# A change to a kernel

A Trainium2 kernel in raw Bass. Each change is traced through the code before it is run; then its result is given, and at the end why.

## The inputs

From the reference program:

~~~python
D_MODEL = 1024
BATCH = 1
SEQ = 256
DEPTH = 2
Q_BLOCK = 128
A_HEADS = 4
A_DH = 64
A_DV = 2 * A_DH
B_HEADS = 8
B_DH = 64
B_PATTERNS = ((128, 1), (512, 4), (2048, 16))
C_HEADS = 8
C_Q_RANK = 384
C_KV_RANK = 256
C_NOPE = 64
C_ROPE = 32
C_DV = 64
ROPE_THETA = 10000.0
N_BRANCHES = 3
BRANCH_WIDTH = A_HEADS * A_DV
MEM_TOKENS = 256
X_HEADS = 4
X_DH = 64
N_GROUPS = 4
EXPERTS_PER_GROUP = 8
N_EXPERTS = N_GROUPS * EXPERTS_PER_GROUP
TOP_K = 2
D_EXPERT = 512
EXPERT_BLOCK = 128
NORM_EPS = 1e-6
COL_SIZES = (A_HEADS * 2 * A_DH, A_HEADS * 2 * A_DH, A_HEADS * A_DV,
             B_HEADS * B_DH, B_HEADS * B_DH, B_HEADS * B_DH,
             C_Q_RANK, C_KV_RANK, C_ROPE, N_BRANCHES * D_MODEL)
IN_COLS = sum(COL_SIZES)
kernel_name = 'hybrid_gated_encoder_block'
_drawn_inputs = setup_inputs
def setup_inputs(seed: int = 0) -> dict:
    key = jax.random.key(seed)
    ks = jax.random.split(key, 32)
    f32 = jnp.float32
    def nrm(k, shape, scale):
        return jax.random.normal(k, shape, f32) * scale
    def gain(k, shape):
        return 1.0 + 0.05 * jax.random.normal(k, shape, f32)
    L, D = DEPTH, D_MODEL
    return {
        'x': nrm(ks[0], (BATCH, SEQ, D), 1.0),
        'mem': nrm(ks[1], (BATCH, MEM_TOKENS, D), 1.0),
        'positions': jnp.broadcast_to(jnp.arange(SEQ, dtype=jnp.int32), (BATCH, SEQ)),
        'mix_norm_g': gain(ks[2], (L, D)),
        'w_in': nrm(ks[3], (L, D, IN_COLS), D ** -0.5),
        'diff_lambda': nrm(ks[4], (L, 4, A_DH), 0.1),
        'diff_subln_g': gain(ks[5], (L, A_DV)),
        'mla_q_norm_g': gain(ks[6], (L, C_Q_RANK)),
        'w_uq': nrm(ks[7], (L, C_Q_RANK, C_HEADS * (C_NOPE + C_ROPE)), C_Q_RANK ** -0.5),
        'mla_kv_norm_g': gain(ks[8], (L, C_KV_RANK)),
        'w_ukv': nrm(ks[9], (L, C_KV_RANK, C_HEADS * (C_NOPE + C_DV)), C_KV_RANK ** -0.5),
        'w_branch': nrm(ks[10], (L, N_BRANCHES, BRANCH_WIDTH, D), BRANCH_WIDTH ** -0.5),
        'w_out': nrm(ks[11], (L, D, D), D ** -0.5),
        'cross_norm_g': gain(ks[12], (L, D)),
        'mem_norm_g': gain(ks[13], (L, D)),
        'w_xq': nrm(ks[14], (L, D, X_HEADS * X_DH), D ** -0.5),
        'w_xkv': nrm(ks[15], (L, D, 2 * X_HEADS * X_DH), D ** -0.5),
        'w_xo': nrm(ks[16], (L, X_HEADS * X_DH, D), (X_HEADS * X_DH) ** -0.5),
        'ffn_norm_g': gain(ks[17], (L, D)),
        'w_group': nrm(ks[18], (L, D, N_GROUPS), D ** -0.5),
        'b_group': nrm(ks[19], (L, N_GROUPS), 0.01),
        'w_router': nrm(ks[20], (L, D, N_EXPERTS), D ** -0.5),
        'b_router': nrm(ks[21], (L, N_EXPERTS), 0.01),
        'w1': nrm(ks[22], (L, N_EXPERTS, D, D_EXPERT), D ** -0.5),
        'w3': nrm(ks[23], (L, N_EXPERTS, D, D_EXPERT), D ** -0.5),
        'w2': nrm(ks[24], (L, N_EXPERTS, D_EXPERT, D), D_EXPERT ** -0.5),
        'final_norm_g': gain(ks[25], (D,)),
    }
def setup_inputs(seed=0):
    import zlib
    import numpy as np
    out = dict(_drawn_inputs(seed))
    spreads = {}
    factors = {'mla_q_norm_g': 3.007, 'mla_kv_norm_g': 2.775, 'cross_norm_g': 3.116, 'b_router': 2.749}
    for name, (base, spread) in spreads.items():
        noise = np.random.default_rng([zlib.crc32(name.encode()), seed]).standard_normal(out[name].shape)
        drawn = base * np.exp(spread * noise) if base else spread * noise
        out[name] = __import__('jax').numpy.asarray(drawn.astype(out[name].dtype))
    for name, factor in factors.items():
        out[name] = (out[name] * factor).astype(out[name].dtype)
    return out
~~~

## The kernel

This version passes the check below. Parts that the changes do not touch are left out, as marked.

~~~python
import math
from contextlib import ExitStack
import concourse.bass as bass
from concourse import mybir
F32 = mybir.dt.float32
I32 = mybir.dt.int32
U32 = mybir.dt.uint32
ALU = mybir.AluOpType
ACT = mybir.ActivationFunctionType
AX_X = mybir.AxisListType.X
P = 128
DEPTH, D, SEQ = 2, 1024, 256
KD = D // P
TT = SEQ // P
A_HEADS, A_DH, A_DV = 4, 64, 128
B_HEADS, B_DH = 8, 64
B_PATTERNS = ((128, 1), (512, 4), (2048, 16))
C_HEADS, C_NOPE, C_ROPE, C_DV = 8, 64, 32, 64
C_Q_RANK, C_KV_RANK = 384, 256
C_DH = C_NOPE + C_ROPE
ROPE_THETA = 10000.0
X_HEADS, X_DH = 4, 64
N_BRANCHES, WIDTH = 3, 512
N_GROUPS, PER_GROUP, N_EXPERTS, D_EXPERT = 4, 8, 32, 512
EPS = 1e-6
TWO_PI = (6.28125, 0.0019350051879882812, 3.0199159795e-07)
NORM_BANKS = (3, 4, 6, 7)
SUM_BANKS = (0, 1, 2, 5)
CROSS_BANKS = (0, 1, 3, 4)
END_BANKS = (5, 2, 0, 1)
ROW_BANKS = (5, 1)
TURN_BANKS = {(1, 0): ((3, 0), (4, 0), (6, 0), (7, 0)), (1, 1): ((0, 0), (2, 0), (0, 2), (2, 2)),
              (2, 0): ((6, 0), (7, 0), (0, 0), (5, 0)), (2, 1): ((1, 0), (7, 2), (0, 2), (5, 2))}
SETUP_ANGLES = 24
ROUTE_STEPS = 24
GROUP_COLS = 8
ROOT_STEPS, HALF_ROOT_STEPS = 10, 12
ROOT_START = 0x5F3759DF
FAR = -1e30
RING = 12
SLOT = 2048
CAP = 32
QUAD = 4
QUADS = N_EXPERTS // QUAD
PASSES = SEQ // CAP
NPB = 3
ROWS_IN, ROWS_OUT = SLOT // D_EXPERT, SLOT // D
CHECK = 4
MEM_SQUARES, MEM_ROOT, MEM_TURN, MEM_KEYS, MEM_VALUES = 2, 3, 5, 6, 7
OFF_AQ, OFF_AK, OFF_AV = 0, 512, 1024
OFF_BQ, OFF_BK, OFF_BV = 1536, 2048, 2560
OFF_CQ, OFF_CKR, OFF_GATE = 3072, 3712, 3744
C_ID, C_BEFORE, C_ONES, C_IOTA, C_GID, C_INV, C_LAM = 0, 128, 256, 384, 417, 449, 450
C_STRIP = 456
STRIP = SEQ + P
C_TURN = C_STRIP + B_HEADS * STRIP
N_CONST = C_TURN + 3 * P
def slopes(n):
    return [2.0 ** (-8.0 * i / n) for i in range(1, n + 1)]
def lam_init(layer):
    return 0.8 - 0.6 * math.exp(-0.3 * layer)
def shape_constants():
    import numpy as np
    c = np.zeros((P, N_CONST), np.float32)
    r = np.arange(P)
    c[:, C_ID:C_ID + P] = r[:, None] == r[None, :]
    c[:, C_BEFORE:C_BEFORE + P] = r[:, None] < r[None, :]
    c[:, C_ONES:C_ONES + P] = 1.0
    half, e = C_ROPE // 2, r % C_ROPE
    same = e[:, None] == e[None, :]
    swap = 1.0 * (e[:, None] == e[None, :] - half) - 1.0 * (e[:, None] == e[None, :] + half)
    strip = r[:, None] // C_ROPE == r[None, :] // C_ROPE
    c[:, C_TURN:] = np.concatenate([same, swap, swap * strip], axis=1)
    c[:, C_IOTA:C_IOTA + N_EXPERTS + 1] = np.arange(N_EXPERTS + 1)
    c[:, C_GID:C_GID + N_EXPERTS] = np.arange(N_EXPERTS) // PER_GROUP
    inv = np.float32(ROPE_THETA) ** (-np.arange(0, C_ROPE, 2, dtype=np.float32) / np.float32(C_ROPE))
    c[:, C_INV] = np.concatenate([inv, inv])[e]
    for layer in range(DEPTH):
        c[:, C_LAM + layer] = lam_init(layer)
        c[:, C_LAM + DEPTH + layer] = 1.0 - lam_init(layer)
    dist = np.abs(np.arange(STRIP)[None, :] - P - r[:, None])
    times = sum((dist % dil == 0) & (dist <= win // (2 * dil) * dil) for win, dil in B_PATTERNS)
    many = np.where(times > 0, np.log(np.maximum(times, 1)), FAR)
    for h, s in enumerate(slopes(B_HEADS)):
        c[:, C_STRIP + h * STRIP:C_STRIP + (h + 1) * STRIP] = many - s * dist
# ... lines 86 to 91 stand in the diff
EARLY_DOUBLES = ("aq", "ak", "av", "bq", "bk", "bv")
AQ, AK, AV, BQ, BK, BV = range(6)
GATES = [(_pair, _n) for _pair in range(4) for _n in range(N_BRANCHES)]
GATE_DOUBLES = [(2 * _i, 2 * _i + 1) for _i in range(6)]
T_BRANCH = {}
def gate_col(g):
    return OFF_GATE + GATES[g][1] * D + GATES[g][0] * 256
def add_double(low, high):
    DOUBLES.append(len(TURNS))
    TURNS.extend([("in", low), ("in", high), ("sums", 0), ("sums", 1)])
def add_gates(n):
    add_double(*[gate_col(g) for g in GATE_DOUBLES[n]])
def add_branches(pair):
    for n in range(N_BRANCHES):
        T_BRANCH[pair, n] = len(TURNS) + n // 2
    TURNS.extend([("branch01", pair), ("branch2", pair)])
for _at in (OFF_AQ, OFF_AK, OFF_AV, OFF_BQ, OFF_BK):
    add_double(_at, _at + 256)
T_C = len(TURNS)
TURNS += [("in", OFF_CQ), ("in", OFF_CQ + 256), ("in_last", 3584)]
add_double(OFF_BV, OFF_BV + 256)
T_UQ = len(TURNS)
TURNS += [("uq", 0), ("uq", 384), ("ukv", 0)]
add_gates(0)
add_gates(1)
add_branches(0)
add_gates(2)
add_branches(1)
add_gates(3)
add_gates(4)
add_branches(2)
add_gates(5)
add_branches(3)
ND = len(DOUBLES)
NE = len(EARLY_DOUBLES)
DOUBLE_BANKS = [(0, 2, 1), (5, 3, 5), (2, 4, 2), (6, 7, 6), (0, 1, 0), (1, 0, 1),
                (0, 1, 0), (1, 0, 1), (5, 6, 5), (2, 3, 2), (4, 5, 4), (7, 2, 7)]
# ... lines 129 to 139 stand in the diff
TURNS += [("out", (_half, _kg)) for _half in range(2) for _kg in range(2)]
EXTRA = 10
AHEAD = [KD + i for i in range(7)] + [2 * KD, 2 * KD + 1, KD - 1]
AGAIN, AGAIN_AT = [KD - 2, KD - 1], [4, 5]
EMPTY = -(len(TURNS) - EXTRA - len(AGAIN)) % RING
Q_BASE = len(TURNS) - EXTRA - len(AGAIN)
PER_QUAD = 2 * KD + 2 * (D_EXPERT // P)
PER_LAYER = Q_BASE + QUADS * PER_QUAD + EMPTY
assert PER_QUAD % RING == 0 and PER_LAYER % RING == 0
CUT = len(TURNS) + RING
CUT_COLS = ((0, 512, 1), (512, 1024, 2), (1024, 2048, QUAD))
JOBS = [(n, T_C + i, 1, e) for i, (n, e) in enumerate([("c0", "dve"), ("c1", "dve"), ("c2", "dve")])]
JOBS += [("kr", None, 0, "dve"), ("cs", None, 0, "act"),
         ("cq0", T_UQ, 0, "act"), ("cqr", T_UQ, 1, "act"), ("cq1", T_UQ + 1, 1, "act"),
         ("ck0", T_UQ + 2, 0, "act"), ("cr", None, 0, "dve"), ("ck1", T_UQ + 2, 0, "dve"),
         ("as0", None, 0, "act"), ("as1", None, 0, "act"),
         ("cv0", T_UQ + 2, 0, "dve"), ("cv1", T_UQ + 2, 1, "dve")]
JOB_NAMES = [j[0] for j in JOBS]
FILL = {4: ["c0"], 6: ["c1"], 7: ["c2"], 8: ["kr", "cs"], 12: ["cq0"], 13: ["cqr", "cq1"], 14: ["ck0", "cr"],
        15: ["ck1", "as0", "as1"], 16: ["cv0"], 17: ["cv1"]}
HALF_FILL = {3: "c0", 5: "c1"}
assert JOB_NAMES == [n for i in sorted(FILL) for n in FILL[i]]
A0, B0, C0, X0, NI = 0, 8, 16, 24, 28
PRODUCED = X0 // 2 + NI - X0
OUTS = 14
SQUARES, SQUARES_AT = 12, {1: 0, 2: 4, 3: 8}
TURNED, TURNED_AT = 12, (0, 4, 8)
COPIES, COPIES_AT, COPIES_DVE = 10, (0, 2, 6), 8
END_ROOT_STEPS = 6
ROOTS = 4 * HALF_ROOT_STEPS + 2 * END_ROOT_STEPS
ROOTS_AT = {n: 2 * (n - 1) * HALF_ROOT_STEPS for n in (1, 2, 3)}
def unit(i):
    return divmod(i, 2) if i < X0 else (X0 // 2 + (i - X0) % 2, (i - X0) // 2)
LAG_T, LAG_PV, LAG_OUT = 2, 3, 4
def count_before(kind, n):
    return sum(kind(j) for j in JOBS[:n + 1])
def bass_hybrid_encoder(nc, x_in, mem_in, pos_in, mix_norm_g, w_in, diff_lambda, diff_subln_g, mla_q_norm_g,
                        w_uq, mla_kv_norm_g, w_ukv, w_branch, w_out, cross_norm_g, mem_norm_g, w_xq, w_xkv,
                        w_xo, ffn_norm_g, w_group, b_group, w_router, b_router, w1, w3, w2, final_norm_g,
                        consts, out):
    ctx = ExitStack()
    with ctx:
        def sb(name, shape, dt=F32):
            return ctx.enter_context(nc.sbuf_tensor(name, shape, dt))
        def sem(name):
            return ctx.enter_context(nc.semaphore(name))
        ring = sb("ring", [P, RING, SLOT])
        con = sb("con", [P, C_STRIP])
        shared = sb("shared", [P, B_HEADS * STRIP + 5 * SEQ])
        strips = shared[:, 0:B_HEADS * STRIP]
        cT = shared[:, B_HEADS * STRIP:].rearrange("p (c n) -> p c n", n=SEQ)
        x = sb("x", [P, TT, D])
        h = sb("h", [P, TT, D])
        hT = sb("hT", [P, KD, SEQ])
        gain = sb("gain", [P, D])
        q0 = sb("q0", [P, KD, SEQ])
        k0 = sb("k0", [P, 4, 2 * SEQ])
        v0 = sb("v0", [P, TT, 512])
        q1 = sb("q1", [P, 4, SEQ])
        k1 = sb("k1", [P, 4, 2 * SEQ])
        v1 = sb("v1", [P, TT, 512])
        kx_wide = sb("kx_wide", [P, 2, 4 * SEQ])
        kx = kx_wide[:, 0, 0:2 * SEQ].rearrange("p (a n) -> p a n", a=2)
        ka, kb = (k[:, 0:2, :].rearrange("p a (b n) -> p (a b) n", n=SEQ) for k in (k0, k1))
        vx = sb("vx", [P, TT, 256])
        prob = sb("prob", [P, NPB, 2, SEQ])
        probT = sb("probT", [P, 2, 2, TT, P])
        oa = sb("oa", [P, 4, SEQ])
        wide = kx_wide[:, 1, :].rearrange("p (a n) -> p a n", a=4)
        dist = sb("dist", [P, TT, SEQ])
        ropes = sb("ropes", [P, 2, SEQ])
        small = sb("small", [P, 64])
        flag = sb("flag", [P, 1], I32)
        gcol = sb("gcol", [P, DEPTH, 6])
        xcol = sb("xcol", [P, 2, KD])
        mcol = sb("mcol", [P, KD])
        mixcol = small[:, 28:28 + KD]
        lamt = sb("lamt", [P, DEPTH])
        stat = sb("stat", [P, 16])
        root = sb("root", [P, 2 * TT, 5])
# ... lines 220 to 226 left out
        before = con[:, C_BEFORE:C_BEFORE + P]
# ... lines 228 to 368 left out
        def double_out(n):
            if n in (AV, BV):
# ... lines 371 to 380 left out
        def double_bank(n, part):
            b = DOUBLE_BANKS[n][{"p1": 0, "p2": 0, "p6": 1, "p7": 1, "p4": 1, "q5": 2, "q3": 2}[part]]
            return bank[b][:, 0:SEQ].rearrange("p (c n) -> p c n", n=P)
        def double_spare(n):
            a = cT[:, 4, :] if n == NE else k1[:, 3, 0:SEQ] if n == BV else wide[:, 2 + n % 2, :]
# ... lines 386 to 674 left out
        def _(act):
# ... lines 676 to 749 left out
            def copy_double(l, n, parts=PARTS):
                c11, c21, c12, c22 = double_out(n)
                s = double_scale(n)
                for part in parts_of(n):
                    if part not in parts or part not in copies_of(n):
                        continue
                    wait_double_made(act, l, n, part)
                    b = double_bank(n, part)
                    if part == "p1":
                        last = nc.scalar.activation(c21, b, ACT.Copy, scale=s)
                    elif part == "p6":
                        last = nc.scalar.activation(c12, b, ACT.Copy, scale=-s)
                    elif part == "p2":
                        last = nc.scalar.activation(c11, b, ACT.Tanh if n >= NE else ACT.Copy, scale=s)
                    elif part == "p7":
                        last = nc.scalar.activation(c22, b, ACT.Copy, scale=-s)
                    else:
                        if l * ND + n >= 2:
                            act.wait_ge(double_joined, (l * ND + n - 2) * DOUBLE_JOINED + 3)
                        if n == NE + 1:
                            act.wait_ge(ca_normed, l * 6 + 6)
                        last = nc.scalar.activation(double_spare(n), b, ACT.Copy, scale=s)
                    last.then_inc(double_copied, 1)
# ... lines 773 to 800 left out
                nc.scalar.activation(yexp[:, 0:512], bank[6][:, :], ACT.Copy).then_inc(S["y_act"], 1)
            def load_mem():
                for t in range(TT):
                    act.dma_start(memx[:, t, :], mem_in[0, t * P:(t + 1) * P, :]).then_inc(mem_tile_in[t], 16)
            load_mem()
            act.dma_start(wxk, w_xkv[0, :, 0:256].rearrange("(k p) n -> p k n", p=P)).then_inc(first_wxk_in, 16)
            act.dma_start(x[:, :, :], x_in[0].rearrange("(t p) n -> p t n", p=P)).then_inc(x_in_s, 16)
            act.wait_ge(setup_pool, 1)
            nc.scalar.activation(small[:, 63:64], stat[:, 8:9], ACT.Square)
            mem_squares(0)
            mem_copies(0)
            first_squares()
            mem_row(0)
            for l in range(DEPTH):
                copy_hT(l)
                copy_double(l, 0)
                copy_double(l, 1)
                if l == 0:
                    act.wait_ge(setup_dve, SETUP_ANGLES)
                    nc.scalar.activation(ropes[:, 0, :], angles[:, 0, :], ACT.Sin)
                    nc.scalar.activation(ropes[:, 1, :], angles[:, 1, :], ACT.Sin)
                    nc.scalar.activation(small[:, 4:8], small[:, 0:4], ACT.Exp).then_inc(setup_act, 1)
                copy_double(l, 2)
                copy_double(l, 3)
                def exps(i):
                    pb, m = i % NPB, mx[:, i % NPB, :]
                    act.wait_ge(maxed, l * NI + (i + 1))
                    plain = i >= C0
                    t = unit(i)[1]
                    if X0 <= i:
                        act.wait_ge(root_step, root_done(l, 1, t))
                    if i >= NPB:
                        act.wait_ge(probs_turned, l * NI + (i - NPB + 1))
                    for j in range(2):
                        src = score_banks(i)[:, j, :] if plain else prob[:, pb, j, :]
                        last = nc.scalar.activation(prob[:, pb, j, :], src, ACT.Exp, bias=m[:, j:j + 1],
                                                    scale=rstd(t) if i >= X0 else 1.0, accum_out=sm[:, pb, j:j + 1])
                    last.then_inc(exped, 1)
                def copy_probsT(i):
                    act.wait_ge(probs_turned, l * NI + (i + 1))
                    u, b = unit(i)
                    n = 1 if i < B0 else 2
                    src = turn_bank(i)[:, 0:n * 256].rearrange("p (j c n) -> p j c n", c=TT, n=P)
                    if i < X0:
                        if i == 2:
                            wait_gain_used(act, l)
                        if u >= 2:
                            act.wait_ge(pv_done, l * PRODUCED + (u - 1))
                        dst = unit_probsT(u)[:, 0:n, :, b * P:(b + 1) * P]
                    else:
                        act.wait_ge(pv_done, l * PRODUCED + (X0 // 2 - 1 if i < X0 + 2 else X0 // 2 + i - X0 - 1))
                        dst = probT[:, i % 2, :, :, :]
                    nc.scalar.activation(dst, src, ACT.Copy).then_inc(probsT_copied, 1)
                for i in range(X0 + LAG_OUT):
                    if LAG_T <= i < X0 + LAG_T:
                        copy_probsT(i - LAG_T)
                    if i == 8:
                        wait_copied(act, l, "c2")
                        nc.scalar.activation(c_squares[2], cT[:, 4, :], ACT.Square).then_inc(ca_squared, 1)
                    if i < X0:
                        exps(i)
                    if i == 5:
                        wait_copied(act, l, "c0")
                        nc.scalar.activation(c_squares[0], cT[:, 0:2, :], ACT.Square).then_inc(ca_squared, 1)
                    if i == 7:
                        wait_copied(act, l, "c1")
                        nc.scalar.activation(c_squares[1], cT[:, 2:4, :], ACT.Square).then_inc(ca_squared, 1)
                    if i == 12:
                        act.wait_ge(out_copied, l * OUTS + 4)
                        act.wait_ge(ca_normed, l * 6 + 5)
                        nc.scalar.activation(wide[:, :, :], oa[:, :, :], ACT.Square).then_inc(ca_squared, 1)
                    for name in FILL.get(i, []):
                        if JOBS[JOB_NAMES.index(name)][3] == "act" and name != "cs":
                            if name == "cq0":
                                wait_copied(act, l, "cs")
                            job(l, name)
                    if i == 15:
                        wait_copied(act, l, "as1")
                        nc.scalar.activation(wide[:, :, :], wide[:, :, :], ACT.Exp, scale=-0.5).then_inc(ca_rstd, 1)
                    if i == 9:
# ... lines 881 to 886 stand in the diff
                        tanh_double(l, NE)
                tanh_double(l, NE + 1)
                copy_double(l, NE + 2)
                tanh_double(l, NE + 2)
                copy_double(l, NE + 3)
                copy_double(l, NE + 4, PARTS[:3])
                tanh_double(l, NE + 3)
                copy_double(l, NE + 4, PARTS[3:])
                tanh_double(l, NE + 4)
                copy_double(l, NE + 5)
                tanh_double(l, NE + 5)
                act.wait_ge(xcol_in, 48 + l * 32)
                def cross_queries(t):
                    act.wait_ge(xq_made, l * 2 + (t + 1))
                    nc.scalar.activation(q1[:, 0:2, t * P:(t + 1) * P], banks[:, t:2 * t + 2:t + 1, 0:P],
                                         ACT.Copy, scale=X_DH ** -0.5).then_inc(qx_copied, 1)
                half_squares(l, 1, 0, 0, h[:, 0, 0:512])
                half_squares(l, 1, 0, 1, h[:, 0, 512:1024])
                half_copies(l, 1, 0, 0)
                half_copies(l, 1, 0, 1)
                half_squares(l, 1, 1, 0, h[:, 1, 0:512])
                cross_queries(0)
                exps(X0)
                half_copies(l, 1, 1, 0)
                exps(X0 + 1)
                half_squares(l, 1, 1, 1, h[:, 1, 512:1024])
                half_copies(l, 1, 1, 1)
                copy_probsT(X0)
                cross_queries(1)
                copy_probsT(X0 + 1)
                exps(X0 + 2)
                exps(X0 + 3)
                copy_probsT(X0 + 2)
                copy_probsT(X0 + 3)
                act.wait_ge(hT_dve, l * COPIES_DVE + COPIES_AT[2])
                half_squares(l, 2, 0, 0, v0[:, 0, :])
                half_squares(l, 2, 0, 1, v0[:, 1, :])
                half_copies(l, 2, 0, 0)
                half_copies(l, 2, 0, 1)
                act.wait_ge(squared, l * SQUARES + SQUARES_AT[2] + 2)
                half_squares(l, 2, 1, 0, v0[:, 0, :])
                half_copies(l, 2, 1, 0)
                half_squares(l, 2, 1, 1, v0[:, 1, :])
                half_copies(l, 2, 1, 1)
                for t in range(TT):
                    act.wait_ge(gained, l * 4 + (2 * t + 2))
                    act.wait_ge(root_step, root_done(l, 2, t))
                    nc.scalar.activation(h[:, t, :], h[:, t, :], ACT.Copy, scale=rstd(t)).then_inc(h_made, 1)
                act.wait_ge(route_ask, l + 1)
                for t in range(TT):
                    nc.scalar.activation(small[:, 16 + 4 * t:20 + 4 * t], logit[:, t, 0:N_GROUPS], ACT.Exp,
                                         bias=small[:, 10 + t:11 + t], accum_out=small[:, 24 + 2 * t:25 + 2 * t])
                    nc.scalar.activation(small[:, 25 + 2 * t:26 + 2 * t], top[:, t, 2, 1:2], ACT.Exp,
                                         bias=small[:, 12 + t:13 + t]).then_inc(route_exp, 1)
                S = main_r
                first = bank[0][:, :].rearrange("p (c n) -> p c n", c=4)
                act.wait_ge(first_gathered, l + 1)
                nc.scalar.activation(xt[:, 0:2, :], bank[5][:, 0:2 * P].rearrange("p (c n) -> p c n", c=2), ACT.Copy).then_inc(first_xt, 1)
                act.wait_ge(S["gathered"], l * (2 * QUADS) + 1)
                nc.scalar.activation(xt[:, 2:4, :], first[:, 2:4, :], ACT.Copy).then_inc(S["xt_act"], 1)
                for q in range(QUADS):
                    if q == 1 and l < DEPTH - 1:
                        act.wait_ge(slot_free, done_at(l, 0, 2 * KD - 1))
                        load_mem()
                    if q == MEM_SQUARES and l < DEPTH - 1:
                        mem_squares(l + 1)
                    if q == MEM_TURN and l < DEPTH - 1:
                        mem_copies(l + 1)
                    if q == MEM_KEYS and l < DEPTH - 1:
                        mem_row(l + 1)
                    if q == CHECK:
                        act.wait_ge(placed, l + 1)
                        plain(act)
                        over = act.value_load(flag[0:1, 0:1], min_val=0, max_val=1)
                        with act.If(over > 0):
                            with act.Fori(0, PASSES - 1) as p:
                                with act.Fori(0, QUADS) as mq:
                                    rd = act.snap(more) + p * QUADS + mq
                                    experts_round(more_r, lambda e: e.wait_ge(more_free, rd * PER_QUAD + (RING + KD)),
                                                  rd, False, True)
# ... lines 967 to 992 left out
        def _(dve):
# ... lines 994 to 1210 left out
            def join_double(l, n):
# ... lines 1212 to 1214 left out
                wait_double_copied(dve, l, n, "p6")
                nc.vector.tensor_tensor(c12, c12, c21, ALU.subtract).then_inc(double_joined, 1)
                wait_double_copied(dve, l, n, "p7")
                nc.vector.tensor_tensor(c22, c22, c21, ALU.subtract).then_inc(double_joined, 1)
                wait_double_copied(dve, l, n, "q5")
                dve.wait_ge(double_joined, done + 2)
                nc.vector.tensor_tensor(c22, c22, double_spare(n), ALU.add).then_inc(double_joined, 1)
                wait_double_made(dve, l, n, "p4")
                nc.vector.scalar_tensor_tensor(c21, double_bank(n, "p4"), s, c21, ALU.mult, ALU.add).then_inc(double_joined, 1)
                wait_double_made(dve, l, n, "q3")
                nc.vector.scalar_tensor_tensor(c12, double_bank(n, "q3"), s, c12, ALU.mult, ALU.add).then_inc(double_joined, 1)
# ... lines 1226 to 1350 left out
            for l in range(DEPTH):
# ... lines 1352 to 1370 left out
                for i in range(X0 + LAG_OUT + 1):
                    if i == 3:
                        join_double(l, BK)
                    if i == 12:
                        join_double(l, BV)
# ... lines 1376 to 1395 left out
                    if i in (1, 4, 5, 6):
                        sum_double(l, BV, (max(i - 3, 0),))
# ... lines 1398 to 1618 left out
        def _(pe):
# ... lines 1620 to 1661 left out
            def job(l, name, first=True, rest=True):
                n = JOB_NAMES.index(name)
                turn, frees = JOBS[n][1:3]
                if first:
                    if n < 2:
                        wait_double_joined(pe, l, BK)
                    elif name in ("cq0", "cqr"):
                        wait_double_joined(pe, l, BV)
# ... lines 1670 to 1735 left out
            def double(l, n, parts=PARTS):
# ... lines 1737 to 1740 left out
                by_token = n in (AV, BV)
# ... lines 1742 to 1761 left out
                for part in parts_of(n):
                    if part not in parts:
                        continue
                    if part == "p1":
# ... lines 1766 to 1769 left out
                    elif part == "p6":
# ... lines 1771 to 1774 left out
                    elif part == "p2":
                        wait_double_copied(pe, l, n, "p1")
                        last = product(bank[a], low[:, 4:8, :], a12, False)
                    elif part == "p7":
                        wait_double_copied(pe, l, n, "p6")
# ... lines 1780 to 1782 left out
                    elif part == "q5":
                        if c == a:
                            wait_double_copied(pe, l, n, "p2")
# ... lines 1786 to 1790 left out
                    elif part == "p4":
                        wait_double_copied(pe, l, n, "p7")
                        wait_sum(4)
                        last = product(bank[b], sums2[:, 4:8, :], a22, False)
                    else:
                        wait_double_copied(pe, l, n, "q5")
# ... lines 1797 to 1803 left out
            def wait_bank_free(l, n, b):
# ... lines 1805 to 1808 left out
                elif n == BV:
# ... lines 1810 to 1914 left out
            def products(l, u):
                pe.wait_ge(probsT_copied, l * NI + (2 * u + 2))
                if 2 * u == B0:
                    wait_double_joined(pe, l, BV)
# ... lines 1919 to 2300 left out
~~~

## The check

Each version is built for the chip and then run in the instruction-level simulator with its race detector on. The run must end, and the outputs must be finite and agree with the reference within bounds. A version can fail by a data race, a semaphore race, a deadlock, NaN or inf, wrong values, a read of memory that it has not written, or a refusal by the build. The simulator fills memory that was never written with NaN and refuses most reads of bytes that still belong to an earlier tile.

## Change 1, to the kernel above

~~~diff
--- before.py
+++ after.py
@@ -86,6 +86,7 @@
     return c
 SIDE_A, SIDE_B, SUM_LOW, SUM_HIGH = range(4)
 PARTS = ("p1", "p6", "p2", "p7", "q5", "p4", "q3")
+PARTS_BV = ("p1", "p2", "p6", "q5", "p7", "p4", "q3")
 FIRST_PARTS = ("p1", "q5", "p6", "p2", "p7", "q3", "p4")
 DOUBLE_MADE, DOUBLE_COPIED, DOUBLE_JOINED = 6, 5, 5
 TURNS, DOUBLES = [], []
@@ -129,11 +130,11 @@
 BRANCH_BANK = {(0, 0): 2, (0, 1): 3, (0, 2): 4, (1, 0): 7, (1, 1): 0, (1, 2): 1,
                (2, 0): 6, (2, 1): 0, (2, 2): 1, (3, 0): 3, (3, 1): 4, (3, 2): 5}
 PIECES = {0: (BK, ("p1", "p6", "p2")), 1: (BK, ("p7", "q5")), 2: (BK, ("p4", "q3")),
-          9: (BV, ("p1",)), 10: (BV, ("p6", "p2", "p7")), 11: (BV, ("q5", "p4", "q3")),
+          9: (BV, ("p1", "p2")), 10: (BV, ("p6", "q5", "p7")), 11: (BV, ("p4", "q3")),
           18: (NE, ("p1",)), 19: (NE, ("p6", "p2")), 20: (NE, ("p7", "q5")), 21: (NE, ("p4", "q3")),
           22: (NE + 1, ("p1", "p6")), 23: (NE + 1, ("p2", "p7")), 24: (NE + 1, ("q5", "p4")), 25: (NE + 1, ("q3",))}
 def parts_of(n):
-    return PARTS if n else FIRST_PARTS
+    return PARTS_BV if n == BV else PARTS if n else FIRST_PARTS
 def copies_of(n):
     return [part for part in parts_of(n) if part not in ("q3", "p4")]
 T_OUT = len(TURNS)
@@ -881,6 +882,7 @@
                         copy_double(l, BV, ("p1",))
                         wait_double_joined(act, l, BK)
                         job(l, "cs")
+                        copy_double(l, BV, ("p2",))
                     elif i in PIECES:
                         copy_double(l, *PIECES[i])
                     if i == 24:
~~~

### Trace

1. Hunks in order.
   - `PARTS_BV` is a new tuple with the same seven names as `PARTS`; only the order differs.
   - `PIECES[9..11]` regroups the BV parts as (p1, p2), (p6, q5, p7), (p4, q3).
   - `parts_of` returns the new tuple for n == BV (5), and `copies_of` follows it. This touches `double_made`, `double_copied`, banks 0 and 1, v1 and the spare in k1.
   - In the ACT loop at i == 9, `copy_double(l, BV, ("p2",))` is added after `job(l, "cs")`.

2. Banks. `DOUBLE_BANKS[5]` is (1, 0, 1), so a = 1, b = 0, c = 1. Then p1, p2, q5, q3 use bank 1 and p6, p7, p4 use bank 0. The old bank 1 order was p1, p2, q5, q3 and the new one is the same; bank 0 keeps p6, p7, p4. Does any accumulation chain break? The Trainium skill's PSUM page says that a first-flag matmul clears the whole bank's bits for the quadrants it writes. Bank 1 still finishes p1+p2 before q5 arrives, and bank 0 is a separate bank.

3. Can PE overwrite bank 1 before ACT has read it? PE p2 has `wait_double_copied(pe, l, n, "p1")`. PE q5 has `if c == a: wait_double_copied(pe, l, n, "p2")`, and c == a here. PE q3 waits for q5 copied. In bank 0, p7 waits for p6 copied and p4 for p7 copied. While ACT reads p2 in bank 1, PE may write p6 in bank 0; while ACT reads p6, PE may write q5 in bank 1. Those pairs are on different banks, so no collision arises.

4. Counts. ACT increments `double_copied` in the order of `parts_of(n)`. The new BV copy order is p1, p2, p6, q5, p7, ordinals 1 to 5. The bodies of `wait_double_copied` and `wait_double_made` are left out. Index 0 already runs in `FIRST_PARTS` order, where q5 is second and p4 last, so a fixed-`PARTS` lookup would not fit it. Both call sites pass `n` and the part name. `DOUBLE_COPIED` = 5 still holds. `DOUBLE_MADE` = 6 against seven parts is a fact of the passing code; q3 is last in both BV orders, so a rule that singles out the last part treats the same part.

5. DVE join at i == 12: waits for p6 (ordinal 3), p7 (5), q5 (4). Its c12 subtraction reads c21, written by p1 before p6. By p7, all five copies are done, c11 from p2 included, so `wait_double_joined` covers v1 for `products`. The p4 and q3 reads wait on `wait_double_made`; DVE reads bank 0 for p4 while PE may write q3 in bank 1.

6. Deadlock at i = 9? ACT runs copy_probsT(7), exps(9), p1 copy, wait for BK joined, cs, p2 copy. PE's p2 needs only the p1 copy, which precedes cs on ACT, so even a cs matmul issued after p2 can go on. BK is joined by DVE at i == 3. PE's loop is left out; the ACT branch at 9 overrides the table, so an entry for 9 existed for another reader, and same-iteration waits were already used, as `0: (BK, ("p1", "p6", "p2"))` shows.

7. At i = 10: PE p6; q5 waits for the p2 copy from ACT's i = 9; p7 waits for the p6 copy, the first of ACT's three. ACT then copies q5, then p7. At i = 11: p4 waits for p7, done at 10; q3 waits for q5, done at 10. ACT's `copy_double(l, BV, ("p4", "q3"))` finds neither in `copies_of` and does nothing. Every copied part appears exactly once: p1, p2 at 9; p6, q5, p7 at 10. No cycle appears.

8. Spare. The q5 copy moves from i = 11 to 10 and writes k1[:, 3, 0:256]. Could that still be in use? `kb` covers k1[:, 0:2, :] only, so B keys lie elsewhere. The wait `double_joined >= (l*ND + 3)*5 + 3` stays. Any other use, for instance by `c_squares`, is on lines left out.

9. Operand side: q5 now runs before p7, and p2 before p6. `sum_double(l, BV, ...)` runs at DVE i = 1, 4, 5, 6, long before. Where ring slots are released inside `double` is left out; index 0 already runs q5 before p7 there, and p4/q3 remain last.

10. Weighing: no fault follows from printed lines. The riskiest access is q5's write into bank 1 over p1+p2, closed by the `c == a` wait on p2's copy. Remaining doubt lies in hidden slot releases and the earlier spare write. The forecast is that it passes.

Verdict before the run: it passes the check (chance of passing: 82 in 100).

### Result

The version passed the check. It also gave the right result on a Trainium2 chip.

## Why change 1 passed

A near version deadlocked:

~~~text
DeadlockException: Deadlock detected!
simulate(): machine quiescent with 6 timeline(s) still parked — deadlock:
  Core 0: ACT waits for PE, PE waits for ACT.
  The program has branches, so an instruction said to be still to come may never run.
  Core 0: ACT is stuck at I-1840 (EventSemaphore, just before kernel.py:854): probs_turned (Sem181) is 10 and must be >= 11. PE I-6238 (Matmult, kernel.py:1914) would add 1, but comes 16 instructions after I-6218, where PE is stuck; 45 more instructions would add to it.
[cut]
~~~

From that version to this one:

~~~diff
--- before.py
+++ after.py
@@ -883,4 +883,5 @@
                         wait_double_joined(act, l, BK)
                         job(l, "cs")
+                        copy_double(l, BV, ("p2",))
                     elif i in PIECES:
                         copy_double(l, *PIECES[i])
~~~

The easiest place to break is ACT's i == 9. `PIECES` now lists `(BV, ("p1", "p2"))` there, but that entry is not what ACT runs: the special branch comes first and `elif i in PIECES` is skipped. The added `copy_double(l, BV, ("p2",))` is therefore ACT's only copy of p2. With it, p1 and p2 are copied at 9 and p6, q5, p7 at 10: five copies, equal to `DOUBLE_COPIED` = 5.

The near version lacks only that line, so ACT makes four copies for BV. It still goes on past i = 10, which fits a semaphore that counts copies without saying which part was copied. The body of `wait_double_copied` is not printed; if it counts copies in `parts_of` order, p6's copy stands in for p2's and the shortage appears at p4, which waits for p7, the fifth. That is the likely place of PE's I-6218. ACT meanwhile is at i == 12, in `copy_probsT(10)`, which with l = 0 needs `probs_turned` >= 11; it is 10, and PE's I-6238, which would add 1, comes 16 instructions after the stuck one.

The deciding rule comes from the code: each part in `copies_of` must be copied exactly once on ACT.

The trace in hindsight. Step 7 decided it: it counted p1, p2 at 9 and p6, q5, p7 at 10, five in all. Step 6 had noted that the branch at 9 overrides the table, which is the fact that the near version missed. Step 4 rested on left-out bodies of the waits and argued from `FIRST_PARTS`; step 8 took it from `kb` alone that B keys lie clear of the spare; step 9 left slot release open. The clean run shows no fault from these for this order: it fits ordinals that follow `parts_of`, and the earlier spare write and the moved q5 raised no race in the simulator. The chip run also gave the right result. Step 10 named q5's write into bank 1 as riskiest, while the near run shows the p2 copy to be the delicate place.

To carry over. When a schedule table is regrouped, check each consumer for a branch that bypasses an entry, and count that every part is still copied exactly once on that engine.
